# A change to a kernel

A Trainium2 kernel in raw Bass. Each change is traced through the code before it is run; then its result is given, and at the end why.

## The inputs

From the reference program:

~~~python
D_MODEL = 1024
BATCH = 1
SEQ = 2048
DEPTH = 1
DEC_BATCH = 8
DEC_SEQ = 8
PAST_LEN = 4096
PAGE_SIZE = 128
HEAD_DIM = 64
H_A = 4
H_B = 6
H_C = 6
D_A = H_A * HEAD_DIM
D_B = H_B * HEAD_DIM
D_C = H_C * HEAD_DIM
D_MIX = D_A + D_B + D_C
D_FF = 4 * D_MODEL
DILATIONS = ((128, 1), (512, 4), (2048, 16))
MAX_WINDOW = 2048
BLK = 128
MLSTM_CHUNK = 128
RMS_EPS = 1e-6
SB_BIAS_INIT = -8.0
PROJ_SIZES = (D_A, D_A, D_A, D_A, H_A, H_A, D_B, D_B, D_B, D_C, D_C, D_C)
PROJ_COLS = sum(PROJ_SIZES)
kernel_name = 'hymba_mlstm_dilated_stickbreaking_step'
_drawn_inputs = setup_inputs
def setup_inputs(seed: int = 0) -> dict:
    key = jax.random.key(seed)
    ks = jax.random.split(key, 24)
    nrm = jax.random.normal
    n_pages = PAST_LEN // PAGE_SIZE
    n_phys = (DEC_BATCH * n_pages * 5) // 4
    wb = min(MAX_WINDOW, PAST_LEN)
    page_table = jax.random.permutation(ks[9], n_phys)[:DEC_BATCH * n_pages]
    page_table = page_table.reshape(DEC_BATCH, n_pages).astype(jnp.int32)
    return {
        'x_prompt': nrm(ks[0], (BATCH, SEQ, D_MODEL), jnp.float32),
        'x_sample': nrm(ks[1], (DEC_BATCH, DEC_SEQ, D_MODEL), jnp.float32),
        'state_mlstm_c': 0.1 * nrm(ks[2], (DEPTH, DEC_BATCH, H_A, HEAD_DIM, HEAD_DIM), jnp.float32),
        'state_mlstm_n': 0.5 * nrm(ks[3], (DEPTH, DEC_BATCH, H_A, HEAD_DIM), jnp.float32),
        'state_mlstm_m': 0.5 * nrm(ks[4], (DEPTH, DEC_BATCH, H_A), jnp.float32),
        'cache_win_k': nrm(ks[5], (DEPTH, DEC_BATCH, wb, H_B, HEAD_DIM), jnp.float32),
        'cache_win_v': nrm(ks[6], (DEPTH, DEC_BATCH, wb, H_B, HEAD_DIM), jnp.float32),
        'cache_sb_k': nrm(ks[7], (DEPTH, n_phys, PAGE_SIZE, H_C, HEAD_DIM), jnp.float32),
        'cache_sb_v': nrm(ks[8], (DEPTH, n_phys, PAGE_SIZE, H_C, HEAD_DIM), jnp.float32),
        'page_table': page_table,
        'w_in': nrm(ks[10], (DEPTH, D_MODEL, PROJ_COLS), jnp.float32) * D_MODEL ** -0.5,
        'b_igate': 0.1 * nrm(ks[11], (DEPTH, H_A), jnp.float32),
        'b_fgate': 3.0 + 0.1 * nrm(ks[12], (DEPTH, H_A), jnp.float32),
        'b_sb': SB_BIAS_INIT + 0.1 * nrm(ks[21], (DEPTH, H_C), jnp.float32),
        'g_mlstm': 1.0 + 0.05 * nrm(ks[13], (DEPTH, D_A), jnp.float32),
        'w_out': nrm(ks[14], (DEPTH, D_MIX, D_MODEL), jnp.float32) * D_MIX ** -0.5,
        'g_pre_mix': 1.0 + 0.05 * nrm(ks[15], (DEPTH, D_MODEL), jnp.float32),
        'g_post_mix': 1.0 + 0.05 * nrm(ks[16], (DEPTH, D_MODEL), jnp.float32),
        'g_pre_mlp': 1.0 + 0.05 * nrm(ks[17], (DEPTH, D_MODEL), jnp.float32),
        'g_post_mlp': 1.0 + 0.05 * nrm(ks[18], (DEPTH, D_MODEL), jnp.float32),
        'w_up': nrm(ks[19], (DEPTH, D_MODEL, D_FF), jnp.float32) * D_MODEL ** -0.5,
        'w_down': nrm(ks[20], (DEPTH, D_FF, D_MODEL), jnp.float32) * D_FF ** -0.5,
    }
def setup_inputs(seed=0):
    import zlib
    import numpy as np
    out = dict(_drawn_inputs(seed))
    spreads = {}
    factors = {'b_sb': 8.0}
    for name, (base, spread) in spreads.items():
        noise = np.random.default_rng([zlib.crc32(name.encode()), seed]).standard_normal(out[name].shape)
        drawn = base * np.exp(spread * noise) if base else spread * noise
        out[name] = __import__('jax').numpy.asarray(drawn.astype(out[name].dtype))
    for name, factor in factors.items():
        out[name] = (out[name] * factor).astype(out[name].dtype)
    return out
~~~

## The kernel

This version passes the check below. Parts that the changes do not touch are left out, as marked.

~~~python
from contextlib import ExitStack
import concourse.bass as bass
from concourse import mybir
F32 = mybir.dt.float32
F32R = mybir.dt.float32r
I32 = mybir.dt.int32
ALU = mybir.AluOpType
ACT = mybir.ActivationFunctionType
AX = mybir.AxisListType
P = 128
D = 1024
KD = D // P
HD = 64
HA, HB, HC = 4, 6, 6
NA, NB, NC = HA * HD, HB * HD, HC * HD
SEQ = 2048
NT = SEQ // P
DB, DT = 8, 8
# ... lines 19 to 22 left out
WIN = 2048
# ... lines 24 to 26 left out
SCALE = HD ** -0.5
# ... lines 28 to 38 left out
class Mem:
# ... lines 40 to 46 left out
    def sb(self, name, shape, dt=F32):
        return self.ctx.enter_context(self.nc.sbuf_tensor(f"{self.phase}_{name}", shape, dt))
    def at(self, name, shape, place, dt=F32):
# ... lines 50 to 56 left out
    def ps(self, name, shape):
        return self.ctx.enter_context(self.nc.psum_tensor(f"{self.phase}_{name}", shape, F32))
    def sem(self, name):
        self.sems.append(self.nc.alloc_semaphore(f"{self.phase}_{name}"))
        return self.sems[-1]
# ... lines 62 to 67 left out
def row_bcast(vec, n):
    return vec.rearrange("(a d) -> a d", a=1).broadcast_to([n, vec.shape[0]])
# ... lines 70 to 72 left out
def project_phase(nc, A, S, O, F):
    TILES = NT + 1
    WIDE = 3 * NC
    with ExitStack() as ctx:
# ... lines 77 to 120 left out
        EX = m.sb("EX", [P, 4, NCH, HA])
        ks = m.sb("ks", [P, NCH, HA])
        gm = m.at("gm", [P, HA, HD], later)
        mask = m.at("mask", [P, P], later)
# ... lines 125 to 130 left out
        ST = m.at("ST", [P, HA, P], later)
        CT = m.at("CT", [P, HA, E1], later)
        NU = m.at("NU", [P, HA, E1], later)
# ... lines 134 to 160 left out
        st_ok = m.sem("st_ok")
# ... lines 162 to 234 left out
        def bank(q):
# ... lines 236 to 309 left out
        def _(sp):
# ... lines 311 to 317 left out
            def tokens(t):
                if t >= 2:
                    sp.wait_ge(ss_ok, t - 1)
                if t < NT:
                    sp.dma_start(X[t % 2][:, :], A["x_prompt"][t * P:(t + 1) * P, :]).then_inc(x_in[t % 2], 16)
                    return
                for half in range(2):
                    sp.dma_start(X[t % 2][half * NS:(half + 1) * NS, :], A["x_sample"][:, :]).then_inc(x_in[t % 2], 16)
# ... lines 326 to 339 left out
            def store(v):
                p, t = divmod(v, TILES)
                s, o = v % 2, PASSES[p][0][0]
                rows = slice(t * P, (t + 1) * P)
# ... lines 344 to 542 left out
        def _(dve):
# ... lines 544 to 643 left out
            def ratio(c):
# ... lines 645 to 656 left out
                dve.tensor_tensor(dn[:, :], dn[:, :], EX[:, 3, c, :], ALU.max).then_inc(num_v, 1)
# ... lines 658 to 662 left out
                dve.tensor_tensor(HO[s][:, :, :], NU[:, :, 0:HD], dn[:, :, None].broadcast_to([P, HA, HD]), ALU.mult).then_inc(ho_ok, 1)
# ... lines 664 to 741 left out
        def _(pe):
# ... lines 743 to 780 left out
            def scores(c):
                i = c % RX
                pe.wait_ge(a_in[i], 48 * (c // RX + 1))
                if c:
                    pe.wait_ge(st_ok, c)
# ... lines 786 to 816 left out
            def within(c):
                pe.wait_ge(st_ok, c + 1)
# ... lines 819 to 823 left out
            def turn_out(c):
                pe.wait_ge(y3_ok, c + 1)
                pe.wait_ge(st_ok, min(c + 2, NCH))
# ... lines 827 to 875 left out
class FirstPair:
    CH = 512
# ... lines 878 to 882 left out
        self.Q, self.K, self.bsb = m.at("Q", [P, SEQ], place), m.at("K", [P, SEQ], place), m.at("bsb", [P, HC], place)
        self.first_in = [m.sem(f"first_in{i}") for i in range(4)]
        self.b_in = m.sem("b_in")
    def load(self, eng, S, q):
        cols = slice(q * self.CH, (q + 1) * self.CH)
        eng.dma_start(self.Q[:, cols], S["qkT"][GC, :, cols]).then_inc(self.first_in[q], 16)
        eng.dma_start(self.K[:, cols], S["qkT"][GC + 3, :, cols]).then_inc(self.first_in[q], 16)
def stick_prompt_phase(nc, A, S, O, F):
    CH, QT_ = 512, 4
# ... lines 892 to 894 left out
    LEAD, TURN, NZ, NR, NW, NT_ = 2, 5, 4, 6, 3, 4
# ... lines 896 to 901 left out
    def width(s):
        return (s % QT_ + 1) * P if diagonal(s) else CH
    def column(v):
        return v % QT_ * P if diagonal(v) else 0
# ... lines 906 to 911 left out
    with ExitStack() as ctx:
        m = Mem(nc, ctx, "pc")
        m.adopt(F.mem)
        Q = [F.Q, m.sb("Q1", [P, SEQ])]
        K = [F.K, m.sb("K1", [P, SEQ])]
        V = [m.sb(f"V{i}", [P, SEQ // P, P]) for i in range(2)]
        PR = [m.sb(f"PR{i}", [P, QT_, 2, CH + 1]) for i in range(2)]
        W = [m.sb(f"W{i}", [P, QT_, 2, CH]) for i in range(NW)]
# ... lines 920 to 925 left out
        mask = m.sb("mask", [P, P])
# ... lines 927 to 957 left out
        def _(pool):
            pool.memset(ident[:, :], 0.0)
            pool.memset(mask[:, :], 0.0).then_inc(consts, 1)
# ... lines 961 to 967 left out
            pool.tensor_copy(mask_r[:, :], mask[:, :]).then_inc(consts, 1)
# ... lines 969 to 979 left out
        def _(sp):
# ... lines 981 to 984 left out
            def load(g):
# ... lines 986 to 988 left out
                sp.dma_start(Q[i][:, :], S["qkT"][g + GC:g + GC + 1, :, 0:SEQ].rearrange("a p t -> p (a t)")).then_inc(qkv_in[i], 16)
                sp.dma_start(K[i][:, :], S["qkT"][g + GC + 3:g + GC + 4, :, 0:SEQ].rearrange("a p t -> p (a t)")).then_inc(qkv_in[i], 16)
# ... lines 991 to 1002 left out
        def _(act):
# ... lines 1004 to 1006 left out
            def gates(s, h):
# ... lines 1008 to 1012 left out
                act.activation(R[u % NR][:, 0:w], ZP[u % NZ][:, 0:w], ACT.Sigmoid, scale=-SCALE, bias=nbsb[:, head:head + 1]).then_inc(r_ok, 1)
                if u >= NR:
                    act.wait_ge(w_ok, u - NR + 1)
                act.activation(G[u % NR][:, 0:w], ZP[u % NZ][:, 0:w], ACT.Sigmoid, scale=SCALE, bias=bsb[:, head:head + 1]).then_inc(g_ok, 1)
            def evict(v, h):
# ... lines 1018 to 1021 left out
                act.activation(T[(2 * v + h) % NT_][:, a:CH], TP[h][:, a:CH], ACT.Copy).then_inc(ta_ok, 1)
            def output(n):
# ... lines 1024 to 1026 left out
                act.activation(YS[n % 2][:, :], YP[:, :], ACT.Copy).then_inc(y_ok, 1)
# ... lines 1028 to 1077 left out
        def _(pe):
# ... lines 1079 to 1105 left out
            def values(v):
                n, (g, c, k), a = chunk(v), spans[v // QT_], column(v)
# ... lines 1108 to 1113 left out
                for h in range(2):
                    d = slice(h * HD, (h + 1) * HD)
                    ins = pe.matmul(YP[d, a:CH], V[g % 2][:, QT_ * k + v % QT_, d], T[(2 * v + h) % NT_][:, a:CH],
                                    start=v in opening, stop=v in closing, skip_group_check=True)
                ins.then_inc(av_ok, 1)
            for s in range(LEAD):
                logits(s)
            for s in range(N + TURN + 1):
                if s + LEAD < N:
                    logits(s + LEAD)
                if 0 <= s - TURN < N:
                    turn(s - TURN)
# ... lines 1126 to 1132 stand in the diff
        j = j % CY
        if j < 8:
            u = 4 * (j % 4) + 2 * (j // 4)
            return 2, (u, u + 1)
        if j < 16:
            return 1, (2 * (j - 8), 2 * (j - 8) + 1)
        n = (j - 16) // 2 * 4 + (j - 16) % 2
        return 0, (n, n + 2)
    def ahead(a):
        return pair(16 - a % CY // 8 * 8 + a % 8)
    def width(b, u):
        return P if b == 2 or u == TILE - 1 and b == 0 or b == 1 and u >= TILE - 4 else 2 * P
    def earlier(b, u):
        return b == 0 and u > 0 or b == 1 and u >= 4
    def tokens(x, b, u, first, n):
        if b == 0:
            return x[:, (u + first) * P:(u + first + n) * P]
        if b == 1:
# ... lines 1151 to 1163 stand in the diff
        if u % 4 < 3 or width(b, u) == P:
            return [(u // 4, 0, width(b, u))]
        return [(u // 4, 0, P), (u // 4 + 1, P, P)]
    def column(acc, b, u, bank, w):
        if b == 2:
            return acc.rearrange("p (i f) -> p f i", f=4)[:, u // 4, :]
        lo = u // 4 * P if b == 1 else max(u * P - bank * 512, 0)
        return acc[:, lo:lo + w]
    opened = {}
    for j in range(CY):
        b, us = pair(j)
        for u in us:
            for bank, _, _ in pieces(b, u):
                opened.setdefault((b > 0, bank), (b, u))
    with ExitStack() as ctx:
        m = Mem(nc, ctx, "pb")
        Q = [m.sb(f"Q{i}", [P, SEQ]) for i in range(3)]
        K = [m.sb(f"K{i}", [P, SEQ]) for i in range(3)]
        QH = [m.sb(f"QH{i}", [P, SEQ], F32R) for i in range(2)]
        KH = [m.sb(f"KH{i}", [P, SEQ], F32R) for i in range(2)]
        VV = [m.sb(f"VV{i}", [P, NU, 2, HD]) for i in range(2)]
# ... lines 1185 to 1192 stand in the diff
        RD = m.sb("RD", [P, SEQ])
        mask = m.sb("mask", [P, 2 * P])
        assert nc.sbuf_base <= T.first
        AC = [m.ps(f"AC{i}", [P, 512]) for i in range(4)]
        ST = m.ps("ST", [P, 2, 512])
# ... lines 1198 to 1203 stand in the diff
        m_out = [m.sem(f"m_out{i}") for i in range(2)]
        r_in = [m.sem(f"r_in{i}") for i in range(2)]
        j_out = [m.sem(f"j_out{i}") for i in range(2)]
        mb_in = [m.sem(f"mb_in{i}") for i in range(2)]
        h_ok = m.sem("h_ok")
        first_in = [m.sem(f"first_in{i}") for i in range(4)]
        sa_ok = m.sem("sa_ok")
        mx_ok = m.sem("mx_ok")
# ... lines 1212 to 1218 stand in the diff
        b3_ok = m.sem("b3_ok")
        fn_ok = m.sem("fn_ok")
        ln_ok = m.sem("ln_ok")
        rd_ok = m.sem("rd_ok")
        y_ok = m.sem("y_ok")
# ... lines 1224 to 1230 stand in the diff
            return slice(h % 2 * HD, (h % 2 + 1) * HD)
        def summed(h):
            return slice((1 - h % 2) * HD, (2 - h % 2) * HD)
        @block.sync
        def _(sp):
            def load_qk(h):
                g, d, i = h // 2, slice(h % 2 * HD, (h % 2 + 1) * HD), h % 3
                if h >= 3:
                    sp.wait_ge(st_ok, upto(h - 3, CY - 1))
                if h == 0:
                    for c in range(4):
                        cols = slice(c * 512, (c + 1) * 512)
                        for dst, src in ((Q[0], S["qkT"][GB]), (K[0], S["qkT"][GB + 3])):
                            for a in range(2 if c or dst is Q[0] else 0):
                                sp.dma_start(dst[a * HD:(a + 1) * HD, cols], src[d, cols]).then_inc(first_in[c], 16)
                    return
                for dst, src in ((Q[i], S["qkT"][GB + g]), (K[i], S["qkT"][GB + 3 + g])):
                    for a in range(2):
                        sp.dma_start(dst[a * HD:(a + 1) * HD, :], src[d, 0:SEQ]).then_inc(qk_in[i], 16)
            def load_v(h):
                if h >= 2:
                    sp.wait_ge(pv_ok, upto(h - 2, CY - 1))
                v = O["p_wv"][:, h * HD:(h + 1) * HD]
                for b, rows in ((2, v.rearrange("(i f) c -> i f c", f=16)), (0, v.rearrange("(n i) c -> i n c", i=P))):
                    sp.dma_start(VV[h % 2][:, b * TILE:(b + 1) * TILE, h % 2, :], rows).then_inc(v_in[h % 2], 16)
                for n in range(4):
                    rows = v[n * 512:(n + 1) * 512, :].rearrange("(i f) c -> i f c", f=4)
                    sp.dma_start(VV[h % 2][:, TILE + 4 * n:TILE + 4 * n + 4, h % 2, :], rows).then_inc(v_in[h % 2], 16)
            def maxima(h):
                s = h % 2
                sp.wait_ge(mx_ok, 2 * upto(h, 15))
                with nc.allow_non_contiguous_dma(reason="one maximum each"):
                    sp.dma_start(S["bm"][h, 0, :].rearrange("(n i) -> i n", i=P), MX[s][:, 0, :]).then_inc(m_out[s], 16)
                for n in range(4):
                    sp.dma_start(S["bm"][h, 1, n * 512:(n + 1) * 512].rearrange("(i f) -> i f", f=4),
                                 MX[s][:, 1, 4 * n:4 * n + 4]).then_inc(m_out[s], 16)
                sp.wait_ge(m_out[s], 16 * 5 * (h // 2 + 1))
                if h >= 2:
                    sp.wait_ge(mj_ok, h - 1)
                sp.dma_start(MR[s][:, :, :], S["bm"][h, 0:2, :].rearrange("b (p f) -> p b f", f=TILE)).then_inc(r_in[s], 16)
            def spread(h):
                s = h % 2
                sp.wait_ge(mj_ok, h + 1)
# ... lines 1274 to 1281 stand in the diff
                    sp.wait_ge(yv_ok, 2)
                sp.dma_start(S["yT"][NA // P + h // 2, kept(h), 0:SEQ], RD[kept(h), :]).then_inc(y_out, 16)
            load_qk(0)
            load_qk(1)
            load_v(0)
            for h in range(HB):
# ... lines 1288 to 1296 left out
                if h >= 1 and h + 2 < HB:
# ... lines 1298 to 1301 left out
            store(HB - 2)
            store(HB - 1)
            sp.wait_ge(T.loaded, 16 * T.LOADS)
        @block.gpsimd
        def _(pool):
            pool.memset(mask[:, :], 0.0).then_inc(consts, 1)
            pool.wait_ge(consts, 1)
            pool.affine_select(out=mask[:, 0:P], in_=mask[:, 0:P], compare_op=ALU.is_ge, fill=NEG, base=0,
                               pattern=[[1, P]], channel_multiplier=-1).then_inc(consts, 1)
            pool.affine_select(out=mask[:, P:], in_=mask[:, P:], compare_op=ALU.is_ge, fill=NEG, base=0,
# ... lines 1312 to 1314 left out
            ins.then_inc(ones_ok, 1)
            pool.wait_ge(ones_ok, 1)
            T.build(pool)
            def select(j):
                b, us = pair(j)
                x = EX[j % NE]
                pool.wait_ge(e_ok, j + 1)
                ins = pool.affine_select(out=x[:, :, 0:P], in_=x[:, :, 0:P], compare_op=ALU.is_ge, fill=0.0, base=0,
                                         pattern=[[0, 2], [1, P]], channel_multiplier=-1)
                n = sum(width(b, u) == 2 * P for u in us)
# ... lines 1325 to 1328 left out
            def output(h, k, selected):
                c = slice(k * 512, (k + 1) * 512)
# ... lines 1331 to 1334 left out
            for j in range(TOTAL):
                select(j)
                if j >= CY and j % CY in (8, 10, 12, 14):
                    output(j // CY - 1, (j % CY - 8) // 2, j + 1)
            for k in range(2):
                output(HB - 1, k, TOTAL)
        @block.scalar
        def _(act):
            for a in range(2):
                act.dma_start(K[0][a * HD:(a + 1) * HD, 0:512], S["qkT"][GB + 3][0:HD, 0:512]).then_inc(first_in[0], 16)
            act.preload_act_table_set("natural_log_exp_and_others")
# ... lines 1346 to 1358 stand in the diff
                if h == 0:
                    act.wait_ge(first_in[i], 64)
                elif i == 0:
                    act.wait_ge(qk_in[h % 3], 64 * (h // 3 + (h % 3 > 0)))
                    if h >= 2:
                        act.wait_ge(sa_ok, upto(h - 2, CY - 1))
                act.activation(QH[h % 2][:, c], Q[h % 3][:, c], ACT.Copy)
                act.activation(KH[h % 2][:, c], K[h % 3][:, c], ACT.Copy).then_inc(h_ok, 1)
            def branches(h, k):
                act.wait_ge(pv_ok, upto(h, 14 + k // 2))
                if h:
                    act.wait_ge(fn_ok, 4 * h)
                act.activation(B3[:, k * 512:(k + 1) * 512], AC[k][:, :], ACT.Copy).then_inc(b3_ok, 1)
            def inverse(h, k):
                c = slice(k * 512, (k + 1) * 512)
                act.wait_ge(fn_ok, 4 * h + k + 1)
                if h and k == 0:
                    act.wait_ge(y_out, 16 * h)
                act.activation(RD[kept(h), c], FN[summed(h), c], ACT.Ln).then_inc(ln_ok, 1)
                act.wait_ge(ln_ok, 4 * h + k + 1)
                act.activation(RD[kept(h), c], RD[kept(h), c], ACT.Exp, scale=-1.0).then_inc(rd_ok, 1)
            for h in range(2):
                for i in range(4):
                    high(h, i)
            for j in range(TOTAL):
                weights(j)
                h, i = divmod(j, CY)
                if i in (18, 19):
                    branches(h, 2 * (i - 18))
                    branches(h, 2 * (i - 18) + 1)
                if h and i in (4, 6, 8, 10):
                    inverse(h - 1, (i - 4) // 2)
                soon, i = divmod(j + LEAD + 5, CY)
                if 2 <= soon < HB and i < 4:
                    high(soon, i)
            for k in range(4):
                inverse(HB - 1, k)
# ... lines 1396 to 1401 stand in the diff
                s = h % 2
# ... lines 1403 to 1413 stand in the diff
                dve.wait_ge(r_in[s], 16 * (h // 2 + 1))
                dve.wait_ge(mx_ok, 2 * upto(h, CY - 1))
                dve.tensor_tensor(MR[s][:, 0, :], MR[s][:, 0, :], MR[s][:, 1, :], ALU.max).then_inc(ja_ok, 1)
                dve.wait_ge(ja_ok, h + 1)
# ... lines 1418 to 1438 stand in the diff
                if h and k == 0:
                    dve.wait_ge(y_ok, 4 * h)
                dve.tensor_tensor(FN[:, k * 512:(k + 1) * 512].rearrange("p (i f) -> p i f", f=4),
                                  AC[k][:, :].rearrange("p (i f) -> p i f", f=4),
# ... lines 1443 to 1456 stand in the diff
                    total(done // CY, (done % CY - 17) // 2)
            for done in range(TOTAL - LAG - 2, TOTAL):
                if done % CY in (17, 19, 21, 23):
                    total(done // CY, (done % CY - 17) // 2)
            for k in range(2, 4):
                c = slice(k * 512, (k + 1) * 512)
                dve.wait_ge(rd_ok, 4 * HB - 4 + k + 1)
                dve.wait_ge(fn_ok, 4 * HB - 4 + k + 1)
                dve.tensor_tensor(RD[kept(HB - 1), c], FN[kept(HB - 1), c], RD[kept(HB - 1), c], ALU.mult).then_inc(yv_ok, 1)
        @block.tensor
        def _(pe):
            def rows(i):
                return slice(i * HALF, (i + 1) * HALF)
            def natural(a):
# ... lines 1471 to 1477 stand in the diff
                    n = 2 if earlier(b, u) else 1
                    ins = pe.matmul(found(a)[:, i, (2 - n) * P:2 * P], tokens(QH[h % 2][rows(i), :], b, u, 0, 1),
                                    tokens(KH[h % 2][rows(i), :], b, u, 1 - n, n), start=True, stop=True)
# ... lines 1481 to 1494 stand in the diff
                if j % CY == 0:
                    pe.wait_ge(v_in[h % 2], 16 * 6 * (h // 2 + 1))
                if h and j % CY in (0, 4):
                    pe.wait_ge(fn_ok, 4 * (h - 1) + 2 + j % CY // 2)
                pe.wait_ge(sel_ok, j + 1)
                for i, u in enumerate(us):
                    for bank, lo, w in pieces(b, u):
                        if b == 0:
                            pe.wait_ge(b3_ok, 4 * h + bank + 1)
# ... lines 1504 to 1512 stand in the diff
                    natural(j + LEAD)
                if j >= LAG:
                    values(j - LAG)
            for j in range(TOTAL - LAG, TOTAL):
                values(j)
class SampleState:
    LOADS = 9 + DB
    def __init__(self, nc, ctx):
# ... lines 1521 to 1533 left out
        self.tri, self.last, self.mask = (m.at(x, [P, NS], place) for x in ("tri", "last", "mask"))
# ... lines 1535 to 1540 left out
    def load(self, eng, A, S):
        eng.dma_start(self.X[:, :], S["nat"][SEQ:SEQ + NS, KA:QB]).then_inc(self.loaded, 16)
        eng.dma_start(self.QT[:, :, :], S["qkT"][0:2, :, SEQ:SEQ + NS].rearrange("g p t -> p g t")).then_inc(self.loaded, 16)
        for h in range(2):
            half = slice(h * HD, (h + 1) * HD)
            eng.dma_start(self.KZ[half, h, :, :], S["qkT"][2:4, half, SEQ:SEQ + NS].rearrange("g p t -> p g t")).then_inc(self.loaded, 16)
        eng.dma_start(self.bias[:, 0:HA], row_bcast(A["b_igate"], NS)).then_inc(self.loaded, 16)
        eng.dma_start(self.bias[:, HA:2 * HA], row_bcast(A["b_fgate"], NS)).then_inc(self.loaded, 16)
        eng.dma_start(self.C0[0:HD, :, :, :], A["state_c"].rearrange("b h e d -> e b h d")).then_inc(self.loaded, 16)
        eng.dma_start(self.C0[HD:HD + 1, :, :, :], A["state_n"].rearrange("(a b) h d -> a b h d", a=1)).then_inc(self.loaded, 16)
        eng.dma_start(self.gm[:, :, :].rearrange("p h e -> p (h e)"), row_bcast(A["g_mlstm"], NS)).then_inc(self.loaded, 16)
        for q in range(DB):
            eng.dma_start(self.mr[q * DT:(q + 1) * DT, :], A["state_m"][q:q + 1, :].broadcast_to([DT, HA])).then_inc(self.loaded, 16)
    def build(self, pool):
        n = NS // DT
        tri, mask, last = (x[:, :].rearrange("p (b t) -> p b t", t=DT) for x in (self.tri, self.mask, self.last))
# ... lines 1557 to 1594 left out
class CachedWindow:
# ... lines 1596 to 1598 left out
        self.K, self.places = [], []
# ... lines 1600 to 1619 left out
    def queries(self, eng, A, S):
        for g, x in ((GB, self.QL), (GB + 3, self.KN)):
            eng.dma_start(x[:, :, :], S["qkT"][g:g + 3, :, SEQ:SEQ + NS].rearrange("g p t -> p g t")).then_inc(self.q_in, 16)
# ... lines 1623 to 1640 left out
def mlstm_sample_phase(nc, A, S, O, W, T):
    E1, ROUNDS = HD + 1, 4
    with ExitStack() as ctx:
# ... lines 1644 to 1657 left out
        EX = m.sb("EX", [NS, 2, HA])
        EE = m.sb("EE", [NS, 2, HA])
        DA, AM, DD, SD, ST = (m.sb(x, [NS, HA, NS]) for x in ("DA", "AM", "DD", "SD", "ST"))
# ... lines 1661 to 1665 left out
        NU = m.sb("NU", [NS, HA, E1])
# ... lines 1667 to 1680 left out
        s_ok, sd_ok, st_ps, st_ok, kw_ok, km_ok, ds_ok = (m.sem(x) for x in ("s_ok", "sd_ok", "st_ps", "st_ok", "kw_ok", "km_ok", "ds_ok"))
# ... lines 1682 to 1701 left out
        def _(sp):
# ... lines 1703 to 1705 left out
            sp.wait_ge(T.y_out, 16 * HB)
# ... lines 1707 to 1713 left out
        def _(act):
# ... lines 1715 to 1723 left out
            act.activation(nf[:, :], nf[:, :], ACT.Exp).then_inc(lf_a, 1)
# ... lines 1725 to 1730 left out
            act.activation(EX[:, :, :], EX[:, :, :], ACT.Exp).then_inc(ex_ok, 1)
# ... lines 1732 to 1736 left out
            act.activation(EE[:, :, :], EE[:, :, :], ACT.Exp).then_inc(ee_ok, 1)
            act.activation(OG[:, :, :], T.X[:, OA - KA:OA - KA + NA].rearrange("p (h e) -> p h e", e=HD), ACT.Exp, scale=-1.0).then_inc(og_a, 1)
            act.wait_ge(st_ps, 1)
            act.activation(ST[:, :, :], pA[0:NS, 1, :].rearrange("p (h t) -> p h t", h=HA), ACT.Copy).then_inc(st_ok, 1)
# ... lines 1741 to 1743 left out
            act.activation(OG[:, :, :], OG[:, :, :], ACT.Exp, scale=-1.0).then_inc(og_ok, 1)
            act.wait_ge(dec_ps, 1)
            act.activation(dec[:, :, :], pB[0:E1, 64:64 + DB * HA].rearrange("p (b h) -> p b h", b=DB), ACT.Copy).then_inc(dec_ok, 1)
# ... lines 1747 to 1749 left out
            act.activation(rs[:, :], sq[:, :], ACT.Ln, scale=1.0 / HD, bias=eps[:, :]).then_inc(ln_ok, 1)
            act.wait_ge(ln_ok, 1)
            act.activation(rs[:, :], rs[:, :], ACT.Exp, scale=-0.5).then_inc(rs_ok, 1)
            act.wait_ge(yt_ok, 1)
            for c in range(2):
                act.dma_start(S["yT"][0:2, :, SEQ + c * NS:SEQ + (c + 1) * NS].rearrange("g p t -> p g t"), YT[:, :, :]).then_inc(W.out, 16)
        @block.vector
        def _(dve):
# ... lines 1758 to 1764 left out
            dve.scalar_tensor_tensor(out=lf[:, :], in0=f[:, :], scalar=0.0, in1=nf[:, :], op0=ALU.min, op1=ALU.subtract).then_inc(lf_ok, 1)
# ... lines 1766 to 1769 left out
            dve.tensor_tensor(aa[:, :], ig[:, :], bb[:, :], ALU.subtract).then_inc(aa_ok, 1)
# ... lines 1771 to 1784 left out
            dve.tensor_tensor(EX[:, 0, :], T.mr[:, :], gg[:, :], ALU.subtract).then_inc(ex_in, 1)
            dve.wait_ge(gm_ok, 1)
            dve.tensor_scalar(EX[:, 1, :], GM[:, 0, :], -1.0, None, ALU.mult).then_inc(ex_in, 1)
            dve.wait_ge(last_ok, 1)
            dve.tensor_tensor(EE[:, 0, :], T.mr[:, :], pB[0:NS, 16 + HA:16 + 2 * HA], ALU.subtract).then_inc(ee_in, 1)
            dve.tensor_tensor(EE[:, 1, :], aa[:, :], pB[0:NS, 16 + HA:16 + 2 * HA], ALU.subtract).then_inc(ee_in, 1)
# ... lines 1791 to 1802 left out
            dve.tensor_tensor(NU[:, :, :], pQ[0:NS, 0:HA * E1].rearrange("p (h e) -> p h e", e=E1),
                              EX[:, 0, :, None].broadcast_to([NS, HA, E1]), ALU.mult).then_inc(num_v, 1)
# ... lines 1805 to 1816 left out
            dve.tensor_tensor(dn[:, :], dn[:, :], EX[:, 1, :], ALU.max).then_inc(num_v, 1)
# ... lines 1818 to 1820 left out
            dve.tensor_tensor(HH[:, :, :], NU[:, :, 0:HD], dn[:, :, None].broadcast_to([NS, HA, HD]), ALU.mult).then_inc(h_ok, 1)
# ... lines 1822 to 1841 left out
        def _(pe):
# ... lines 1843 to 1879 left out
            pe.wait_ge(st_ok, 1)
# ... lines 1881 to 1896 left out
        self.K = [W.K[2], W.K[0], W.K[1], m.sb("K3", [P, self.NP, NC])]
# ... lines 1898 to 1920 left out
    row = [[lg[count(WIN + t - pos)] for pos in cached] + [lg[count(t - new)] for new in range(DT)] for t in range(DT)]
    rest = [0.0] * len(row[0])
    return ((row + row) + [rest] * (2 * DT)) * 3
def dilated_sample_phase(nc, A, S, O, W, G):
# ... lines 1925 to 1931 left out
    with ExitStack() as ctx:
        m = Mem(nc, ctx, "sd")
        K, V, k_in, v_in = W.K, W.V, W.k_in, W.v_in
# ... lines 1935 to 2152 left out
def stick_sample_phase(nc, A, S, O, W, G, E):
# ... lines 2154 to 2158 left out
    with ExitStack() as ctx:
# ... lines 2160 to 2208 left out
        e_ok = m.sem("e_ok")
# ... lines 2210 to 2423 left out
        def _(pe):
# ... lines 2425 to 2482 left out
            def values(n):
# ... lines 2484 to 2488 left out
                for quad in range(0, NP, 4):
                    for g in range(PAIRS):
                        for c in range(4):
                            ins = pe.matmul(YP[c * HW:(c + 1) * HW, g * P:(g + 1) * P], T[s][:, quad + c, g, :], VP[q][:, quad + c, g * P:(g + 1) * P],
                                            start=(q == 0 and quad == 0 and g == 0), stop=(q == NG - 1 and quad == NP - 4),
                                            skip_group_check=True)
# ... lines 2495 to 2521 left out
class FirstChunk:
    CH, H, EARLY = 704, 352, 3
# ... lines 2524 to 2551 left out
    def tokens(self, eng, S, t):
        eng.dma_start(self.Y[t][:, :, :], S["yT"][:, :, t * P:(t + 1) * P].rearrange("g p t -> p g t")).then_inc(self.y_in[t], 16)
# ... lines 2554 to 2590 left out
def mix_out_phase(nc, A, S, O, E):
    with ExitStack() as ctx:
# ... lines 2593 to 2596 left out
        W = E.W[:]
# ... lines 2598 to 2802 left out
def mlp_phase(nc, A, S, O, E):
    CH, H = 704, 352
# ... lines 2805 to 2808 left out
    RW, RB, AHEAD = 4, 3, 3
    TQ = 6
# ... lines 2811 to 2830 left out
    def pair(c, p):
        return c * PAIRS + p
# ... lines 2833 to 2838 left out
    def target(c, q):
        t, rows = c * CH + q * P, rows_of(c, q)
# ... lines 2841 to 2850 left out
    with ExitStack() as ctx:
# ... lines 2852 to 2865 left out
        V = m.sb("V", [P, H])
# ... lines 2867 to 2959 left out
        def _(sp):
# ... lines 2961 to 2981 left out
            def load_x(c, q):
                rows = rows_of(c, q)
# ... lines 2984 to 3029 left out
        def _(pool):
# ... lines 3031 to 3035 left out
            def tokens(c, kk):
                n, t = prepared(c, kk), prepared(c, kk) // 7 * 4
                pieces_in(pool, c, kk)
                b = [piece(c, kk, j) for j in range(4)]
                last = None
                for e, (out, x, y) in enumerate(((C[0], b[1], b[0]), (C[1], b[3], C[0][:, :]), (C[2], b[3], b[1]), (C[3], b[2], C[1][:, :]))):
                    if c and kk:
                        pool.wait_ge(tl_ok, n - 7 + e + 1)
                    elif c and e == 0:
                        pool.wait_ge(ul_ok, 4 * c * PAIRS)
                    if e == 1:
                        pool.wait_ge(tt_ok, t + 1)
                    if e == 3:
                        pool.wait_ge(tt_ok, t + 2)
                    pool.tensor_tensor(out[:, :], x, y, ALU.subtract).then_inc(tt_ok, 1)
# ... lines 3051 to 3057 left out
            for q in range(0, TQ, 2):
                c, rows = NCH - 1, rows_of(NCH - 1, q)
# ... lines 3060 to 3063 left out
        def _(act):
            act.dma_start(g_post[:, :], row_bcast(A["g_post_mlp"], P)).then_inc(g_in, 16)
            def move(i):
                b, j = divmod(i, 8)
                rows = (WIN - DT) // 8
# ... lines 3069 to 3079 left out
            def tokens(c, kk, e):
                name = operands(c)[e]
                if c:
                    act.wait_ge(mm_ok, number["U", c - 1, PAIRS - 1, 6] + 1)
                if name[0] == "T":
                    i = int(name[1])
                    act.wait_ge(tt_ok, prepared(c, kk) // 7 * 4 + i)
                    src = C[i - 1][:, :]
                else:
                    pieces_in(act, c, kk)
                    src = piece(c, kk, {"B11": 0, "B21": 2, "B22": 3}[name])
                act.activation(TH[kk][:, RHS.index(name), :], src, ACT.Copy).then_inc(th_ok, 1)
# ... lines 3092 to 3127 left out
            def square(c, q):
                t, rows = c * TQ + q, rows_of(c, q)
# ... lines 3130 to 3183 left out
        def _(dve):
# ... lines 3185 to 3206 left out
            def tokens(c, kk, e):
                name = operands(c)[e]
                dve.wait_ge(th_ok, prepared(c, kk) + e + 1)
                src = C[int(name[1]) - 1][:, :] if name[0] == "T" else piece(c, kk, {"B11": 0, "B21": 2, "B22": 3}[name])
                j = RHS.index(name)
                dve.tensor_tensor(TL[kk][:, j, :], src, TH[kk][:, j, :].bitcast(F32), ALU.subtract).then_inc(tl_ok, 1)
# ... lines 3213 to 3243 left out
            def finish(c, q):
                t, rows = c * TQ + q, rows_of(c, q)
# ... lines 3246 to 3297 left out
        def _(pe):
# ... lines 3299 to 3342 left out
            def turn(c, q):
                rows, t = rows_of(c, q), c * TQ + q
# ... lines 3345 to 3364 left out
def build(nc, A, O):
    S = {name: nc.dram_tensor(f"scratch_{name}", shape, F32).ap() for name, shape in (
        ("nat", (TP, NATC)),
        ("xh", (NT + 1, P, D)),
        ("xl", (NT + 1, P, D)),
        ("qkT", (GROUPS, P, TP)),
        ("bm", (HB, 3, SEQ)),
# ... lines 3372 to 3375 left out
    with ExitStack() as whole:
        E = FirstChunk(nc, whole)
        with ExitStack() as ctx:
            F = FirstPair(nc, ctx)
            project_phase(nc, A, S, O, F)
            stick_prompt_phase(nc, A, S, O, F)
        with ExitStack() as ctx:
            with ExitStack() as inner:
                T = SampleState(nc, inner)
                dilated_prompt_phase(nc, A, S, O, T)
                W = CachedWindow(nc, ctx)
# ... lines 3387 to 3416 left out
    for name, arg, shape in _INS:
# ... lines 3418 to 3421 left out
    for name, shape, _ in _OUTS:
# ... lines 3423 to 3426 left out
~~~

## The check

Each version is built for the chip and then run in the instruction-level simulator with its race detector on. The run must end, and the outputs must be finite and agree with the reference within bounds. A version can fail by a data race, a semaphore race, a deadlock, NaN or inf, wrong values, a read of memory that it has not written, or a refusal by the build. The simulator fills memory that was never written with NaN and refuses most reads of bytes that still belong to an earlier tile.

## Change 1, to the kernel above

~~~diff
--- before.py
+++ after.py
@@ -1126,7 +1126,7 @@
                 if 0 <= s - TURN - 1 < N:
                     values(s - TURN - 1)
 def dilated_prompt_phase(nc, A, S, O, T):
-    CY, NU, LEAD, LAG, NE = 24, 48, 36, 3, 6
+    CY, NU, LEAD, LAG, NE, JOINT = 24, 48, 36, 3, 6, 16
     TOTAL = HB * CY
     TILE, HALF = SEQ // P, P // 2
     def pair(j):
@@ -1151,13 +1151,6 @@
             lo = (u // 4 + first) * P
             return x.rearrange("p (m f) -> p f m", f=4)[:, u % 4, lo:lo + n * P]
         return x.rearrange("p (m f) -> p f m", f=16)[:, u, :]
-    def both(x, b, us, w):
-        u = us[0]
-        if b == 0:
-            return x[:, u * P:(u + 4) * P].rearrange("p (a q) -> p a q", a=2)
-        if b == 1:
-            return x.rearrange("p (m f) -> p f m", f=4)[:, u % 4:u % 4 + 2, u // 4 * P:u // 4 * P + w]
-        return x.rearrange("p (m f) -> p f m", f=16)[:, u:u + 2, :]
     def pieces(b, u):
         if b:
             return [(u % 4, 0, width(b, u))]
@@ -1185,8 +1178,9 @@
         MX = [m.sb(f"MX{i}", [P, 3, TILE]) for i in range(2)]
         MR = [m.sb(f"MR{i}", [P, 2, TILE]) for i in range(2)]
         MJ = [m.sb(f"MJ{i}", [P, TILE]) for i in range(2)]
-        MB = [m.sb(f"MB{i}", [P, SEQ]) for i in range(2)]
-        junk = [m.sb(f"junk{i}", [P, 2 * P]) for i in range(2)]
+        MB = [m.sb(f"MB{i}", [P, SEQ], F32R) for i in range(2)]
+        neg = m.sb("neg", [P, P], F32R)
+        junk = [m.sb(f"junk{i}", [P, 2 * P]) for i in range(4)]
         EX = [m.sb(f"EX{i}", [P, 2, 2 * P]) for i in range(NE)]
         B3 = m.sb("B3", [P, SEQ])
         FN = m.sb("FN", [P, SEQ])
@@ -1198,6 +1192,7 @@
         SA = m.ps("SA", [P, 2, 512])
         consts = m.sem("consts")
         ones_ok = m.sem("ones_ok")
+        neg_ok = m.sem("neg_ok")
         yv_ok = m.sem("yv_ok")
         qk_in = [m.sem(f"qk_in{i}") for i in range(3)]
         v_in = [m.sem(f"v_in{i}") for i in range(2)]
@@ -1212,7 +1207,6 @@
         ja_ok = m.sem("ja_ok")
         mj_ok = m.sem("mj_ok")
         st_ok = m.sem("st_ok")
-        sub_ok = m.sem("sub_ok")
         e_ok = m.sem("e_ok")
         sel_ok = m.sem("sel_ok")
         pv_ok = m.sem("pv_ok")
@@ -1224,7 +1218,11 @@
         y_out = T.y_out
         block = ctx.enter_context(nc.Block())
         def found(a):
-            return ST if a < LEAD and a % 2 else SA
+            lo = (a // 2 if a < LEAD else a) % 2 * 2 * P
+            return (ST if a < LEAD and a % 2 else SA)[:, :, lo:lo + 2 * P]
+        def shifted(j, i, w):
+            lo = j % 2 * 2 * P
+            return ST[:, i, lo:lo + w]
         def upto(h, j):
             return CY * h + j + 1
         def kept(h):
@@ -1274,8 +1272,8 @@
                 sp.dma_start(S["bm"][h, 2, :].rearrange("(p f) -> p f", f=TILE), MJ[s][:, :]).then_inc(j_out[s], 16)
                 sp.wait_ge(j_out[s], 16 * (h // 2 + 1))
                 if h >= 2:
-                    sp.wait_ge(sub_ok, upto(h - 2, CY - 1))
-                sp.dma_start(MB[s][:, :], row_bcast(S["bm"][h, 2, :], P)).then_inc(mb_in[s], 16)
+                    sp.wait_ge(st_ok, upto(h - 2, CY - 1))
+                sp.dma_start(MB[s][:, :].bitcast(F32), row_bcast(S["bm"][h, 2, :], P)).then_inc(mb_in[s], 16)
             def store(h):
                 sp.wait_ge(y_ok, 4 * h + (4 if h < HB - 1 else 2))
                 if h == HB - 1:
@@ -1346,13 +1344,15 @@
             def weights(j):
                 b, us = pair(j)
                 x = EX[j % NE]
-                act.wait_ge(sub_ok, j + 1)
+                act.wait_ge(st_ok, j + 1)
+                if j >= NE:
+                    act.wait_ge(pv_ok, j + 1 - NE)
                 w = [width(b, u) for u in us]
                 if w[0] == w[1]:
-                    ins = act.activation(x[:, :, 0:w[0]], x[:, :, 0:w[0]], ACT.Exp, scale=SCALE)
+                    ins = act.activation(x[:, :, 0:w[0]], shifted(j, slice(None), w[0]), ACT.Exp, scale=SCALE)
                 else:
-                    act.activation(x[:, 0, 0:w[0]], x[:, 0, 0:w[0]], ACT.Exp, scale=SCALE)
-                    ins = act.activation(x[:, 1, 0:w[1]], x[:, 1, 0:w[1]], ACT.Exp, scale=SCALE)
+                    act.activation(x[:, 0, 0:w[0]], shifted(j, 0, w[0]), ACT.Exp, scale=SCALE)
+                    ins = act.activation(x[:, 1, 0:w[1]], shifted(j, 1, w[1]), ACT.Exp, scale=SCALE)
                 ins.then_inc(e_ok, 1)
             def high(h, i):
                 c = slice(i * 512, (i + 1) * 512)
@@ -1396,6 +1396,11 @@
         @block.vector
         def _(dve):
             T.pad(dve)
+            dve.memset(neg[:, :].bitcast(F32), 0.0).then_inc(neg_ok, 1)
+            dve.wait_ge(neg_ok, 1)
+            for i in range(2):
+                ins = dve.memset(neg[i * HALF:i * HALF + 1, :].bitcast(F32), -1.0)
+            ins.then_inc(neg_ok, 1)
             dve.wait_ge(consts, 3)
             def maximum(a):
                 h, (b, us) = a // CY, ahead(a)
@@ -1403,11 +1408,11 @@
                 if a % CY == 0 and h >= 2:
                     dve.wait_ge(m_out[s], 16 * 5 * (h // 2))
                 dve.wait_ge(sa_ok, a + 1)
-                if 0 < a <= LEAD:
-                    dve.wait_ge(mx_ok, 2 * a)
+                if a >= 2:
+                    dve.wait_ge(mx_ok, 2 * (a - 1))
                 for i, u in enumerate(us):
                     c = slice(0 if earlier(b, u) else P, 2 * P)
-                    dve.tensor_tensor_reduce(out=junk[i][:, c], in0=found(a)[:, i, c], in1=mask[:, c], scale=1.0, scalar=-3e38,
+                    dve.tensor_tensor_reduce(out=junk[a % 2 * 2 + i][:, c], in0=found(a)[:, i, c], in1=mask[:, c], scale=1.0, scalar=-3e38,
                                              op0=ALU.add, op1=ALU.max, accum_out=MX[s][:, b, u:u + 1]).then_inc(mx_ok, 1)
             def joint(h):
                 s = h % 2
@@ -1418,21 +1423,6 @@
                 if h >= 2:
                     dve.wait_ge(j_out[s], 16 * (h // 2))
                 dve.tensor_tensor(MJ[s][:, :], MR[s][:, 0, :], MX[s][:, 2, :], ALU.max).then_inc(mj_ok, 1)
-            def shifted(j):
-                h, (b, us) = j // CY, pair(j)
-                x = EX[j % NE]
-                if j % CY == 0:
-                    dve.wait_ge(mb_in[h % 2], 16 * (h // 2 + 1))
-                dve.wait_ge(st_ok, j + 1)
-                if j >= NE:
-                    dve.wait_ge(pv_ok, j + 1 - NE)
-                w = [width(b, u) for u in us]
-                if w[0] == w[1]:
-                    ins = dve.tensor_tensor(x[:, :, 0:w[0]], ST[:, :, 0:w[0]], both(MB[h % 2], b, us, w[0]), ALU.subtract)
-                else:
-                    for i, u in enumerate(us):
-                        ins = dve.tensor_tensor(x[:, i, 0:w[i]], ST[:, i, 0:w[i]], tokens(MB[h % 2], b, u, 0, w[i] // P), ALU.subtract)
-                ins.then_inc(sub_ok, 1)
             def total(h, k):
                 dve.wait_ge(pv_ok, upto(h, 17 + 2 * k))
                 dve.wait_ge(b3_ok, 4 * h + 4)
@@ -1443,14 +1433,12 @@
                                   B3[:, :].rearrange("p (f i) -> p i f", f=4)[:, P * k:P * k + P, :], ALU.add).then_inc(fn_ok, 1)
             for a in range(LEAD):
                 maximum(a)
-                if a == CY + 8:
-                    joint(0)
+            joint(0)
             for j in range(TOTAL):
-                shifted(j)
                 if j + LEAD < TOTAL:
                     maximum(j + LEAD)
                 h, i = divmod(j, CY)
-                if i == CY - (LEAD - CY) and h + 1 < HB:
+                if i == JOINT and h + 1 < HB:
                     joint(h + 1)
                 done = j - LAG - 2
                 if done >= 0 and done % CY in (17, 19, 21, 23):
@@ -1471,7 +1459,7 @@
                 h, (b, us) = a // CY, ahead(a)
                 if a % CY in (0, 2, 4, 6):
                     pe.wait_ge(h_ok, 4 * h + a % CY // 2 + 1)
-                free = a - 1 if a < LEAD else a
+                free = a - 3 if a < LEAD else a - 1
                 if free > 0:
                     pe.wait_ge(mx_ok, 2 * free)
                 for i, u in enumerate(us):
@@ -1481,14 +1469,21 @@
                 ins.then_inc(sa_ok, 1)
             def scores(j):
                 h, (b, us) = j // CY, pair(j)
-                if j:
-                    pe.wait_ge(sub_ok, j)
-                else:
+                if j == 0:
                     pe.wait_ge(mx_ok, 2 * LEAD)
+                    pe.wait_ge(neg_ok, 2)
+                if j >= 2:
+                    pe.wait_ge(e_ok, j - 1)
                 for i, u in enumerate(us):
                     w = width(b, u)
-                    ins = pe.matmul(ST[:, i, 0:w], tokens(K[h % 3][rows(i), :], b, u, 0, 1),
-                                    tokens(Q[h % 3][rows(i), :], b, u, 0, w // P), start=True, stop=True)
+                    pe.matmul(shifted(j, i, w), tokens(K[h % 3][rows(i), :], b, u, 0, 1),
+                              tokens(Q[h % 3][rows(i), :], b, u, 0, w // P), start=True, stop=False, skip_group_check=True)
+                if j % CY == 0:
+                    pe.wait_ge(mb_in[h % 2], 16 * (h // 2 + 1))
+                for i, u in enumerate(us):
+                    w = width(b, u)
+                    ins = pe.matmul(shifted(j, i, w), neg[rows(i), :], tokens(MB[h % 2][rows(i), :], b, u, 0, w // P),
+                                    start=False, stop=True, skip_group_check=True)
                 ins.then_inc(st_ok, 1)
             def values(j):
                 h, (b, us) = j // CY, pair(j)
@@ -1504,9 +1499,9 @@
                         ins = pe.matmul(column(AC[bank], b, u, bank, w), VV[h % 2][:, b * TILE + u, :, :].rearrange("p a e -> p (a e)"),
                                         EX[j % NE][:, i, lo:lo + w], start=opened[(b > 0, bank)] == (b, u), stop=True, skip_group_check=True)
                 ins.then_inc(pv_ok, 1)
-            pe.wait_ge(ones_ok, 1)
             for a in range(LEAD):
                 natural(a)
+            pe.wait_ge(ones_ok, 1)
             for j in range(TOTAL):
                 scores(j)
                 if j + LEAD < TOTAL:
~~~

### Trace

1. Hunks in order.
- Constants: `JOINT = 16` is added.
- `both` is removed.
- Buffers: `MB` becomes F32R, `neg` [P, P] F32R is new, `junk` goes from 2 to 4.
- Semaphores: `neg_ok` is new and `sub_ok` is gone.
- `found(a)` now returns a 256-column half of `ST` or `SA`. `shifted(j, i, w)` is a half of `ST[:, i]`.
- SP: the `MB` reload waits on `st_ok` and writes through `.bitcast(F32)`.
- ScalarE: `weights` reads PSUM `ST` directly, with waits on `st_ok` and `pv_ok`.
- VectorE: `neg` is filled, the `mx_ok` wait in `maximum` changes, `joint(0)` moves after the lead loop, and the subtraction goes.
- TensorE: `free` becomes `a - 3` or `a - 1`. `scores` adds a second, accumulating matmul of `neg` and `MB` and waits on `e_ok`. The `ones_ok` wait moves later.

2. Arithmetic of the new matmul. `neg` is zero except partitions 0 and 64, which hold -1. Contracting over `rows(i)` (0-63 or 64-127) gives -MB[0 or 64, q] in every output partition. `MB` is a row broadcast, so the result is S - m, and `scale=SCALE` then matches the old form. `tokens(MB..., 0, w // P)` selects the same columns as `tokens(Q...)`, including `b == 1`, where `lo + n * P` ends by 512 because u >= 12 has width P. Rounding of m in F32R is the same for all keys of a query, so it cancels in the ratio of sum to total. Values hold.

3. Accumulation bits. For each bank `ST[:, i]`, the K·Q matmul has `start=True` and the `neg` matmul `start=False`. Could score j+1 clear j's bits midway? Both matmuls of j are issued before anything of j+1, and TensorE matmuls complete in program order. Groups i=0 and i=1 sit in different banks, so their clears do not meet. Row tile 0 always writes bank 0 of the pair and row tile 1 the other, which also avoids two row tiles in one bank.

4. First write of `neg`. The zero memset increments `neg_ok` to 1 and VectorE waits for it. The second -1 memset raises it to 2, and its FIFO predecessor wrote row 0. `pe.wait_ge(neg_ok, 2)` at j=0 covers the read. Both writes go through an F32 view and start at partition 0 or 64, and the DMA view has equal dtypes, so it needs no cast. Whether the builder wants F32R operands written as F32R is not printed.

5. Space. `neg` adds 512 B and `junk` 2048 B per partition, bounded by `assert nc.sbuf_base <= T.first`. `T.first` is left out, so that total cannot be formed. PSUM stays at 4 + 2 + 2 = 8 banks.

6. Address reuse in `natural`. For a < 36 the slots go a=0 SA low, 1 ST low, 2 SA high, 3 ST high, 4 SA low. At a=4, `free` = 1 and `mx_ok >= 2` means maximum(0) is done, the earlier owner. At a=36 (SA low), `free` = 35 covers maximum(32), the owner. At a=37 (SA high), `free` = 36 covers 34. At the last, a=143, `free` = 142 covers 141. Byte reuse is ordered.

7. Address reuse in `scores` and `EX`. scores(2) waits `e_ok >= 1`, so weights(0) has left half 0; scores(143) waits 142, so weights(141) is done. scores(0) waits `mx_ok >= 72`, so the lead readers of `ST` are done. weights(6) waits `pv_ok >= 1`, so `EX[0]` is free. `junk` slot a%2*2+i is guarded by `mx_ok >= 2*(a-1)`, which includes maximum(a-2).

8. Does the half split hold at the level of PSUM banks? One fp32 bank is 512 columns, so `ST[:, i, 0:256]` and `ST[:, i, 256:512]` are the same bank, on all four quadrants. scores(0) fills columns 0-127 and raises `st_ok` to 1. ScalarE then runs weights(0), reading banks `ST[:, 0]` and `ST[:, 1]`. TensorE goes through natural(36) to scores(1), whose guard `if j >= 2` skips the `e_ok` wait. No printed wait there holds scores(1) until weights(0) ends. In the middle, scores(50) waits `e_ok >= 49`, so weights(48) is done and weights(49) may be reading the same bank while the PE writes it.

9. The Trainium skill's PSUM page says a TensorE write and a ScalarE or VectorE access to one bank and quadrant at once raises `PSUM_COLLISION`, even at disjoint columns, with no arbitration, and asks that guards go by bank and not by address. The old code kept this: `sub_ok >= j` emptied `ST` before each score, and `natural` alternated `ST` with `SA` or waited for all earlier maxima.

10. The same question for VectorE, met earlier. maximum(2) reads `SA` columns 256-511. natural(4) writes `SA` columns 0-255 after only `mx_ok >= 2`, so maximum(1) and maximum(2) need not be finished. Nothing else on TensorE waits there: h_ok at a=4 concerns `QH`. For odd a, maximum(3) against natural(5) in `ST` is alike. For a >= 36, natural(37) waits for maxima through 35, leaving maximum(36) free to read the same `SA` bank. The pair is unordered in every trip.

11. Removed waits. `sub_ok` guarded `MB` (now `st_ok`, raised by the last `neg` matmul, the real reader), `ST` (now `e_ok`) and `EX` (the `pv_ok` wait moved to ScalarE). The `mb_in` wait moved to PE before the first `neg` matmul of each head. All are present.

12. Deadlock. joint(1) runs on VectorE at j=16, after maximum(52); it needs natural(47) from PE trip 11, before scores(24) waits for `mb_in[1]`. joint(2) runs at j=40, and its `MB` reload needs `st_ok >= 24`, long met. At PE trip 19, values(16) needs `b3_ok`, which ScalarE gives after weights(18), needing scores(18) and values(14) from trip 17. total(0, 0) on VectorE at j=22 needs values(17) from PE trip 20, whose natural(56) needs maxima through 54. No cycle appears in the printed lines; part of SP's loop is left out.

13. Weighing. Values, bits, bytes and semaphores close. The bank pairs of steps 8 and 10 do not: TensorE writes one half of a bank with a VectorE or ScalarE read of the other half unordered, first at natural(4). By the bank rule this is a conflict, and it repeats throughout. The remaining doubt is whether the detector compares banks or only bytes; by bytes alone the version would pass. The forecast is a data race in the form of a PSUM bank conflict.

Verdict before the run: it fails with a data race (chance of passing: 42 in 100).

### Result

The version failed with a data race.

~~~text
PsumBankConflict: PSUM bank conflict (core 0): PE WRITE(pb_SA) and the earlier DVE READ(pb_SA) both use PSUM bank 6, partitions 0-31, and nothing orders them: the earlier instruction is DVE instruction #881 and engine PE is only synchronized with DVE instructions through #874.
Prior Instruction I-15236 : DVE TENSOR_TENSOR_REDUCE_ADD_MAX wait:S[pb_sa_ok]>=1 out=[dt.float32@pb_junk0_set+128:[[256, 128], [1, 128]], dt.float32@pb_MX0_set:[[48, 128], [1, 1]]] in=[dt.float32@pb_SA_set+128:[[1024, 128], [1, 128]], dt.float32@pb_mask_set+128:[[256, 128], [1, 128]], -300000000000000000000000000000000000000, 1] isa_opcode=174 verify=True op_name=TENSOR_TENSOR_REDUCE_ADD_MAX rd1_en=True subdim=0 shape=CustomDveShape.TTSS imm2=0.0 row=1 perf_max=0 stateful=False 
Current Instruction I-15938 :  PE Matmult wait:S[pb_h_ok]>=2 out=[dt.float32@pb_SA_set+256:[[1024, 128], [1, 256]]] in=[dt.float32r@pb_KH0_set+384:[[2048, 64], [1, 256]], dt.float32r@pb_QH0_set+512:[[2048, 64], [1, 128]]] start_tensor_calc=True stop_tensor_calc=True tile_size=(64, 128) tile_position=(0, 0) 
~~~

## Trying a fix

Step 10 found this fault, but it bites earlier: PE `Matmult` (`h_ok>=2`, `SA+256`) is natural(2); DVE #881 (`sa_ok>=1`, `SA+128`) is maximum(0). PE is synchronized only through #874 because `free` is -1. Both printed guards, including step 8's `e_ok`, must cover whole banks.

~~~diff
--- before.py
+++ after.py
@@ -1460,5 +1460,5 @@
                 if a % CY in (0, 2, 4, 6):
                     pe.wait_ge(h_ok, 4 * h + a % CY // 2 + 1)
-                free = a - 3 if a < LEAD else a - 1
+                free = a - 1 if a < LEAD else a
                 if free > 0:
                     pe.wait_ge(mx_ok, 2 * free)
@@ -1473,6 +1473,6 @@
                     pe.wait_ge(mx_ok, 2 * LEAD)
                     pe.wait_ge(neg_ok, 2)
-                if j >= 2:
-                    pe.wait_ge(e_ok, j - 1)
+                if j:
+                    pe.wait_ge(e_ok, j)
                 for i, u in enumerate(us):
                     w = width(b, u)
~~~

natural(2) now waits for maximum(0), and from a=36 each write waits for maximum(a - 1). scores(j) waits for weights(j - 1), so `ST` is empty of readers. No cycle follows: weights(j - 1) needs only values through j - 7, and joint(1) runs after maximum(52), before natural(54) needs maximum(53). Space is unchanged. The risk is a second fault in the F32R shift matmul or a left-out SP wait; it seems small. Chance of passing: 85 in 100.

The patched version passed the check.

The run confirms that the two guards in `natural` and `scores` together clear the check; neither was tested alone, and the patched version was not run on a chip. The patch cures the fault, since each write now waits for the bank's last reader. It keeps the TensorE subtraction but gives up what the halves were for: scores(j + 1) beside weights(j), in the lead, natural(a + 2) beside maximum(a), and, from a=36, natural(a + 1) beside maximum(a). No further printed place needs mending. The try's "needs only values through j - 7" counts only the wait in `weights`: on ScalarE, `branches` stands before weights(19) and weights(20) and needs values(14) and values(15). TensorE issues those in trips 17 and 18, before scores(20) and scores(21), so there is still no cycle there.

## Why change 1 failed

The deciding rule is the Trainium skill's PSUM page: order accesses by bank and quadrant, not by address. Before the change `free = a - 1` in the lead and `sub_ok` in `scores` did so. A chip would be harmed whenever the two overlap: the page gives `PSUM_COLLISION` and wrong reads, even at disjoint columns. How often they overlap was not run.

The trace in hindsight. Step 10 decided it, by asking for the bank rather than the bytes.

Step 13, "first at natural(4)", is false: the first is natural(2).

Step 10, "unordered in every trip", is too wide: natural(36) waits `mx_ok` >= 70, so maxima through 34 are done, and maximum(35) reads `ST`.

The result settles step 13's doubt: the checker compares banks.

Step 8's second fault, scores(1) against weights(0), was not reached by the failing run. The patched version orders it: scores(1) waits `e_ok` >= 1. Its pass also settles step 4's doubt for the memsets of `neg` and the DMA into `MB` through an F32 view, as far as the build and the simulator go. It fits steps 5 and 12 too, which rested partly on left-out lines: the space assertion held and no deadlock appeared, with guards stricter than those that step 12 traced.

To carry over. When a change splits a PSUM bank into halves for double buffering and loosens the waits to match, check every access against the other engines' unfinished accesses to the same bank and quadrant, at any column, starting with the first trips, where a guard such as `if free > 0` issues no wait.
